# A change to a kernel

A Trainium2 kernel in raw Bass. Each change is traced through the code before it is run; then its result is given, and at the end why.

## The inputs

From the reference program:

~~~python
D_MODEL = 1024
BATCH = 1
SEQ = 128
DEPTH = 2
DEC_BATCH = 1
DEC_SEQ = 256
PAST_LEN = 128
GRID_W = 64
EPS = 1e-6
NEG_BIG = -1e30
ATTN_QBLK = 128
A_HEADS = 4
A_DIM = 32
ROPE_BASE = 10000.0
B_HEADS = 4
B_DK = 64
B_DV = 64
B_CHUNK = 32
C_HEADS = 4
C_DIM = 64
NA_WIN_H = 8
NA_WIN_W = 16
NA_QW = 16
NA_KW = NA_QW + NA_WIN_W
D_GROUPS = 4
D_GROUP_DIM = 64
A_W = A_HEADS * 2 * A_DIM
B_KW = B_HEADS * B_DK
B_VW = B_HEADS * B_DV
C_W = C_HEADS * C_DIM
D_W = D_GROUPS * D_GROUP_DIM
MIX_W = A_W + B_VW + C_W + D_W
PROJ_SPLITS = (A_W, A_W, A_W, B_KW, B_KW, B_KW, B_VW, B_VW, C_W, C_W, C_W, D_W)
PROJ_W = 3 * A_W + 3 * B_KW + 2 * B_VW + 3 * C_W + D_W
N_EXPERTS = 16
N_GROUPS = 4
TOP_K = 2
D_EXPERT = 512
kernel_name = "hybrid_dit_prefix_step"
_drawn_inputs = setup_inputs
def setup_inputs(seed: int = 0) -> dict:
    key = jax.random.key(seed)
    ks = jax.random.split(key, 26)
    f32 = jnp.float32
    nrm = lambda k, shape, s: jax.random.normal(k, shape, f32) * s
    return {
        "x_prompt": nrm(ks[0], (BATCH, SEQ, D_MODEL), 1.0),
        "x_sample": nrm(ks[1], (DEC_BATCH, DEC_SEQ, D_MODEL), 1.0),
        "cache_diff_k": nrm(ks[2], (DEC_BATCH, DEPTH, A_HEADS, PAST_LEN, 2 * A_DIM), 1.0),
        "cache_diff_v": nrm(ks[3], (DEC_BATCH, DEPTH, A_HEADS, PAST_LEN, 2 * A_DIM), 1.0),
        "cache_na_k": nrm(ks[4], (DEC_BATCH, DEPTH, C_HEADS, PAST_LEN, C_DIM), 1.0),
        "cache_na_v": nrm(ks[5], (DEC_BATCH, DEPTH, C_HEADS, PAST_LEN, C_DIM), 1.0),
        "state_hgrn": nrm(ks[6], (DEC_BATCH, DEPTH, 2, B_HEADS, B_DK, B_DV), 0.5),
        "c": nrm(ks[7], (DEC_BATCH, D_MODEL), 1.0),
        "c_ctx": nrm(ks[8], (D_MODEL,), 1.0),
        "norm1_g": 1.0 + nrm(ks[9], (DEPTH, D_MODEL), 0.05),
        "norm2_g": 1.0 + nrm(ks[10], (DEPTH, D_MODEL), 0.05),
        "ada_w": nrm(ks[11], (DEPTH, D_MODEL, 6 * D_MODEL), 0.5 * D_MODEL ** -0.5),
        "ada_b": nrm(ks[12], (DEPTH, 6 * D_MODEL), 0.02),
        "w_in": nrm(ks[13], (DEPTH, D_MODEL, PROJ_W), D_MODEL ** -0.5),
        "w_out": nrm(ks[14], (DEPTH, MIX_W, D_MODEL), MIX_W ** -0.5),
        "diff_lambda": nrm(ks[15], (DEPTH, 4, A_DIM), 0.1),
        "diff_subln_g": 1.0 + nrm(ks[16], (DEPTH, 2 * A_DIM), 0.05),
        "hgrn_lb_logits": nrm(ks[17], (DEPTH, 2, B_KW), 0.5),
        "hgrn_norm_g": 1.0 + nrm(ks[18], (DEPTH, B_DV), 0.05),
        "na_rpb": nrm(ks[19], (DEPTH, C_HEADS, 2 * NA_WIN_H - 1, 2 * NA_WIN_W - 1), 0.5),
        "router_w": nrm(ks[20], (D_MODEL, N_EXPERTS), D_MODEL ** -0.5),
        "router_b": nrm(ks[21], (N_EXPERTS,), 0.01),
        "moe_w_gate": nrm(ks[22], (DEPTH, N_EXPERTS, D_MODEL, D_EXPERT), D_MODEL ** -0.5),
        "moe_w_up": nrm(ks[23], (DEPTH, N_EXPERTS, D_MODEL, D_EXPERT), D_MODEL ** -0.5),
        "moe_w_down": nrm(ks[24], (DEPTH, N_EXPERTS, D_EXPERT, D_MODEL), D_EXPERT ** -0.5),
        "final_norm_g": 1.0 + nrm(ks[25], (D_MODEL,), 0.05),
    }
def setup_inputs(seed=0):
    import zlib
    import numpy as np
    out = dict(_drawn_inputs(seed))
    spreads = {}
    factors = {'state_hgrn': 8.0, 'hgrn_norm_g': 4.049}
    for name, (base, spread) in spreads.items():
        noise = np.random.default_rng([zlib.crc32(name.encode()), seed]).standard_normal(out[name].shape)
        drawn = base * np.exp(spread * noise) if base else spread * noise
        out[name] = __import__('jax').numpy.asarray(drawn.astype(out[name].dtype))
    for name, factor in factors.items():
        out[name] = (out[name] * factor).astype(out[name].dtype)
    return out
~~~

## The kernel

This version passes the check below. Parts that the changes do not touch are left out, as marked.

~~~python
import math
from contextlib import ExitStack
import numpy as np
import concourse.bass as bass
from concourse import mybir
F32 = mybir.dt.float32
U32 = mybir.dt.uint32
ALU = mybir.AluOpType
ACT = mybir.ActivationFunctionType
AX = mybir.AxisListType.X
P = 128
D = 1024
KC = D // P
L = 2
NT = 3
# ... lines 16 to 20 left out
NE = 16
FE = 512
FC = FE // P
BANKS = 8
# ... lines 25 to 34 left out
ADA_FIRST = [0, 1, 2, 3]
ADA_REST = list(range(4, 12))
WIN_ORDER = [2, 0, 1, 3, 4, 5]
EXP_PER_BODY = 4
CAP = 96
SMALL = 64
FIXED = 2
CAPS = [CAP, CAP, SMALL, CAP] + [SMALL, CAP, SMALL, CAP] * 2 + [SMALL] * 4
RANKS = NE - FIXED
NLARGE = CAPS[FIXED:].count(CAP)
RANK_OF = [CAPS[FIXED:at].count(CAPS[at]) + (0 if CAPS[at] == CAP else NLARGE) for at in range(FIXED, NE)]
# ... lines 46 to 49 left out
EJOBS = ["xt0", "xt1", "zt", "a", "dn0", "dn1", "u"]
NBODY = NE // EXP_PER_BODY
# ... lines 52 to 55 left out
def uses_before(kind, e):
    if kind == "gate_rows":
        return sum(1 if c == CAP else 2 for c in CAPS[:e])
    if kind == "small":
        return sum(c == SMALL for c in CAPS[:e])
    return sum(c == CAP for c in CAPS[:e]) if kind in LARGE_ONLY else e
def use_of(kind, i, es):
    if isinstance(i, int):
        return uses_before(kind, i * EXP_PER_BODY + es)
    per_body = uses_before(kind, 2 * EXP_PER_BODY) - uses_before(kind, EXP_PER_BODY)
    return i * per_body + (uses_before(kind, EXP_PER_BODY + es) - per_body)
def cap_of(i, es):
    return CAPS[i * EXP_PER_BODY + es] if isinstance(i, int) else CAPS[EXP_PER_BODY + es]
HELD = [4, None]
BETWEEN = [[(l, j) for j in ADA_REST] for l in range(L)]
AHEAD = [[(l + 1, j) for j in ADA_FIRST if l + 1 < L] for l in range(L)]
PRE = [[("ada", 0, j) for j in ADA_FIRST if l == 0] + [("win", l, j) for j in WIN_ORDER] + [("ada", m, j) for m, j in BETWEEN[l]]
       + [("wout", l, j) for j in range(2)] + [("ada", m, j) for m, j in AHEAD[l]] for l in range(L)]
# ... lines 74 to 81 left out
for l in range(L):
    for blk, slot in list(zip(PRE[l], MIX_SLOTS[l])) + [(("expert", l, q), expert_slot(q)) for q in range(3 * NE)]:
        BEFORE[blk] = LAST_IN.get(slot)
# ... lines 85 to 90 stand in the diff
for l in range(L):
    early = [("expert", l, q) for q in range(2)]
    ahead = PRE[l][len(PRE[l]) - len(AHEAD[l]):]
# ... lines 94 to 109 left out
def group(l, j):
    return MOD_ORDER.index((l, j)) // 4
def dense_jobs(l, what):
    kind = what[0]
    if kind in ("cq", "ck", "cvdu"):
# ... lines 115 to 121 left out
    if kind == "mod":
        return [("mod", group(*BETWEEN[l][what[1] - 1]))]
# ... lines 124 to 128 left out
def layer_jobs(l):
# ... lines 130 to 144 left out
    jobs += [("gbc", l, 0, s, b) for s in range(2) for b in range(2)] + [("mT", l, c) for c in (0, 1, 4, 5)]
    jobs += [("wo", l, 0, 0), ("wo", l, 1, 0)] + dense_jobs(l, ("mod", 8)) + [("mT", l, 2), ("mT", l, 3)]
    h2, hb = ([[(kind, l, t, b) for b in range(2)] for t in range(NT)] for kind in ("h2", "hb"))
    jobs += [("wo", l, 0, 1)] + h2[0] + [("wo", l, 1, 1)] + hb[0] + [("wo", l, 0, 2)] + h2[1] + [("wo", l, 1, 2)] + hb[1]
    jobs += [("rt", l, 0)] + h2[2] + [("lg", l), ("rt", l, 1)] + hb[2] + [("gbc", l, 1, s, b) for s in range(2) for b in range(2)]
    jobs += [("pos", l), ("cnt", l), ("lst", l)]
    return jobs
def place_jobs():
    place, n, uses = {}, 0, [0] * BANKS
    for l in range(L):
        for job in layer_jobs(l):
# ... lines 156 to 159 left out
        if AHEAD[l]:
            b = EJOBS.index("u")
            uses[b] += 1
            place[("mod", group(*AHEAD[l][-1]))] = (b, uses[b])
        for b, kind in enumerate(EJOBS):
# ... lines 165 to 169 left out
        for n_cm, kind in enumerate(("xt0", "xt1", "a", "u", "zt", "dn0")):
# ... lines 171 to 174 left out
def hybrid_step(nc, x_prompt, x_sample, cache_diff_k, cache_diff_v, cache_na_k, cache_na_v, state_hgrn, ada_w, ada_b,
# ... lines 176 to 179 left out
    with ExitStack() as ctx:
        def sb(name, shape, dt=F32):
            return ctx.enter_context(nc.sbuf_tensor(name, shape, dt))
        def sem(name):
            return ctx.enter_context(nc.semaphore(name))
# ... lines 185 to 190 left out
        bbuf = sb("bbuf", [P, 3852])
# ... lines 192 to 211 left out
        ps = ctx.enter_context(nc.psum_tensor("ps", [P, BANKS, 512], F32))
        def carve(buf, at, *shape):
            names = "abcde"[:len(shape)]
            v = buf[:, at:at + int(np.prod(shape))]
            if len(shape) == 1:
                return v
            return v.rearrange(f"p ({' '.join(names)}) -> p {' '.join(names)}", **dict(zip(names, shape)))
        def strided(v, offset, *dims):
            return bass.AP(v.tensor, v.offset + offset, [list(v.ap[0])] + [list(d) for d in dims])
# ... lines 221 to 231 left out
        htok = carve(big, 0, NT, D)
# ... lines 233 to 241 left out
        def hidden_half(t, b):
            return htok[:, t, :].rearrange("p (k q a) -> p q k a", k=KC, q=KC)[:, 4 * b:4 * b + 4]
        def by_row(v):
            return v.rearrange("p (q a k) -> p q k a", q=4, k=KC)
        yr = [carve(buf, 0, NT, D) for buf in (big, bbuf)]
        late = carve(bbuf, NT * D, NT, P)
        pick_diag = carve(kdT[:, :, :, :].rearrange("p a b c -> p (a b c)"), 0, len(PE_PICKS), P)
        fin = ring[:, SLOTS - 1, 0:D]
        gate_rows = [carve(bbuf, 2 * D, D), carve(big, 2 * NT * D, D)]
        junk = carve(big, 2 * NT * D, D)
        qT = carve(bbuf, 0, HP, T)
        kT = carve(bbuf, HP * T, 2, HP, T)
        C2 = carve(bbuf, 3 * HP * T, HP, NT, 258)
        inplace = carve(bbuf, 20 * P, 2 * NT, CAP)
        record = carve(bbuf, 20 * P + 2 * NT * CAP, 2 * NT, 3, NE)
        moved_lists = carve(bbuf, 0, RANKS, 3, RANKS)
        lists = carve(bbuf, 3 * RANKS * RANKS, 3 * NE)
        picked = carve(bbuf, 3 * RANKS * RANKS + 3 * NE, RANKS, 3)
# ... lines 260 to 265 left out
        prob = carve(slot3, 0, 2, 2, T)
        wT = carve(slot3, 4 * T, 2, T)
        aqT = carve(slot3, 6 * T, HP, T)
# ... lines 269 to 274 stand in the diff
            return carve(dbuf, 2 * D + at * KC * CAP, KC, cap)
        def turned_rows(p, cap):
            return p[:, 0:4 * CAP].rearrange("p (a b) -> p a b", a=4)[:, :, 0:cap]
# ... lines 278 to 281 left out
        rows2 = carve(dbuf, 2 * D + 2 * KC * CAP + FC * CAP, 512)
# ... lines 283 to 340 left out
        diag = carve(bbuf, 0, 4, 4, P)
        scaled = carve(bbuf, 16 * P, 512)
        logit, score, selv = rtr(NT, NE), rtr(NT, NE), rtr(NT, NE)
        eqv, oh1, oh2, rest, slotc = (rtr(NT * 4, 4) for _ in range(5))
        both, tmp3 = strided(oh1, 0, [NT * NE, 2], [NE, NT], [1, NE]), rtr(2, NT, NE)
# ... lines 346 to 362 left out
        full = [sem(f"bank{b}_filled") for b in range(BANKS)]
        free = [sem(f"bank{b}_read_out") for b in range(BANKS)]
        landed = [sem(f"slot{s}_landed") for s in range(ESLOTS)]
        d_x, d_const, d_par, d_row, d_out = (sem(n) for n in ("x_landed", "consts_landed", "params_landed", "rows_landed", "outputs_stored"))
        d_st, d_y = sem("scan_states_stored"), sem("y_stored")
# ... lines 368 to 374 stand in the diff
        s_sel, s_nov = (sem(n) for n in ("choices_ready", "overflow_count_ready"))
        s_order, s_perm, s_silu = (sem(n) for n in ("expert_order_ready", "ordered_lists_ready", "small_silu_ready"))
        s_late, d_init = sem("late_rows_known"), sem("expert_rows_first_written")
        s_fold, s_rows_out, s_grow = sem("late_rows_gated"), sem("expert_rows_gated"), sem("gates_of_rows_ready")
        sync_passed, pool_passed = sem("sync_passed"), sem("pool_passed")
        ov = [{k: sem(f"ov{l}_{k}") for k in ("weights_landed", "tensor", "vector", "scalar", "list_landed", "gathered", "stored",
# ... lines 381 to 385 left out
        d_cache, d_state, d_bias, d_fin = (sem(n) for n in ("cache_landed", "state_landed", "bias_landed", "final_gain_landed"))
        ch_dve, ch_act, ch_pool = (sem(n) for n in ("vector_step", "scalar_step", "pool_step"))
        s_expc, s_sc, s_lbl, s_lbe = (sem(n) for n in ("exp_c_ready", "silu_c_ready", "init_exponents_ready", "init_exps_ready"))
        s_ss, s_root = (sem(n) for n in ("sumsq_ready", "two_roots_ready"))
        s_xn = [sem(f"xnorm_ready{t}") for t in range(NT)]
        s_mod, s_e, s_f, s_lf = (sem(n) for n in ("modulation_ready", "exp_z_ready", "forget_ready", "log_forget_ready"))
        s_diff, s_dec, s_X = (sem(n) for n in ("exponents_ready", "decays_ready", "operands_ready"))
        s_rope, s_bias, s_mx, s_pr, s_w = (sem(n) for n in ("rope_done", "bias_masked", "neg_max_ready", "c_latent_probs_ready", "weights_ready"))
        s_pss, s_psd, s_post = (sem(n) for n in ("sub_meansq_ready", "sub_deviations_ready", "subnorm_ready"))
        s_rows, s_half, s_up = sem("modulation_blocks_read"), sem("up_halves_copied"), sem("up_halves_added")
        s_yh = sem("result_halves_copied")
        s_diag, s_sq, s_rstd = sem("gate_diagonals_ready"), sem("head_squares_ready"), sem("head_rstd_ready")
        s_x, s_rl, s_re, s_y = (sem(n) for n in ("residual_done", "logits_ready", "router_exp_ready", "result_ready"))
        def bank(job, i=0):
            b, nth = place[job]
            return b, nth + i
        def begin(pe, job, i=0):
            b, nth = bank(job, i)
            if place[job][1] > 1:
                pe.wait_ge(free[b], nth - 1)
            return ps[:, b, :]
        def place_of(job):
            return ps[:, bank(job)[0], :]
        def ready(eng, job, i=0):
            b, nth = bank(job, i)
            eng.wait_ge(full[b], nth)
            return ps[:, b, :]
        def moved(eng, job, i=0):
            b, nth = bank(job, i)
            eng.wait_ge(free[b], nth)
        def release(eng, ins, job, i=0):
            b, nth = bank(job, i)
# ... lines 418 to 446 left out
        def read_by(kind, e):
            if CAPS[e] == CAP:
# ... lines 449 to 455 left out
        def exponents(eng, step, l, u):
            t, hp = UNITS[u]
            c2, out = C2[:, hp, t, :], dec[u % 2]
            for n, m in enumerate(LEVELS):
                M, nb = 2 * m, P // (2 * m)
                ref = strided(c2, m, [129, 2], [M, nb], [0, m])
                right, left = (strided(c2, 1 + o_, [P, 2], [M, nb], [1, m]) for o_ in (m, 0))
                step(eng.tensor_tensor(strided(out, n * 2 * P + P + m, [-P, 2], [M, nb], [1, m]), right, ref, ALU.subtract))
                step(eng.tensor_tensor(strided(out, n * 2 * P, [P, 2], [M, nb], [1, m]), ref, left, ALU.subtract))
# ... lines 465 to 469 left out
            eng.tensor_copy(out[:, at + 4 * P:at + 4 * P + 2], strided(c2, 128, [129, 2])).then_inc(s_diff, 1)
# ... lines 471 to 474 left out
        def stored(eng, l, i, c):
            n = 16 * ((NE - LATE) // 2 * l + c // 2)
            if isinstance(i, int):
                if n + 16 * (EXP_PER_BODY // 2) * i > 0:
                    eng.wait_ge(d_sc[c % 2], n + 16 * (EXP_PER_BODY // 2) * i)
            else:
                eng.wait_ge(d_sc[c % 2], i * (16 * (EXP_PER_BODY // 2)) + n)
        block = ctx.enter_context(nc.Block())
        @block.sync
        def _(sp):
# ... lines 485 to 516 left out
            for l in range(L):
                for i_n, blk in enumerate(ISSUE[l]):
# ... lines 519 to 527 left out
                    elif kind == "expert":
                        if j == HELD[l]:
                            sp.wait_ge(d_g[0], 16 * (NE // 2 * l + 1))
# ... lines 531 to 560 left out
        def _(pool):
            n_pool = [0]
            def step(ins):
                n_pool[0] += 1
                ins.then_inc(ch_pool, 1)
                pool.wait_ge(ch_pool, n_pool[0])
# ... lines 567 to 577 left out
            for l in range(L):
# ... lines 579 to 597 left out
                for t in range(2):
# ... lines 599 to 601 left out
                    sn = ropes[:, t, :].unsqueeze(1).broadcast_to([P, 16, 16])
                    step(pool.tensor_tensor(rr[:, :, :, 0], pr[:, :, :, 1], sn, ALU.mult))
                    step(pool.tensor_tensor(rr[:, :, :, 1], pr[:, :, :, 0], sn, ALU.mult))
                    step(pool.tensor_tensor(v, v, ropec[:, t, :].unsqueeze(1).broadcast_to([P, 16, 32]), ALU.mult))
# ... lines 606 to 608 left out
                if l == 0:
                    for rows_, src in ((yrow[0:2 * P], x_prompt[0]), (yrow[2 * P:2 * T], x_sample[0])):
                        pool.dma_start(rows_.rearrange("(p k) d -> p k d", k=2),
                                       src.unsqueeze(1).broadcast_to([src.shape[0], 2, D])).then_inc(d_init, 16)
                    pool.dma_start(skew, rpb_pad.unsqueeze(1).broadcast_to([L * H * RPB_H, GRID_W, RPER])).then_inc(d_skew, 16)
# ... lines 614 to 632 left out
                pool.tensor_tensor(bv3, bv3, namask.unsqueeze(1).broadcast_to([P, 32, GRID_W]), ALU.add).then_inc(s_bias, 1)
# ... lines 634 to 646 left out
                for n, o_ in enumerate((oA, oB)):
# ... lines 648 to 657 left out
                    step(pool.tensor_tensor(heads, heads, rstd.unsqueeze(3).broadcast_to([P, NT, H, 64]), ALU.mult))
                    gain = gsub[:, n, l, :].unsqueeze(1).unsqueeze(1).broadcast_to([P, NT, H, 64])
# ... lines 660 to 664 left out
                pool.wait_ge(d_hrow, 16 * NT * (l + 1))
                pool.wait_ge(s_lst, 2 * l + 1)
                def gather(e):
# ... lines 668 to 674 stand in the diff
                pool.wait_ge(s_nov, l + 1)
                n_ov = pool.value_load(ovt[0:1, 0:1], min_val=0, max_val=MAXOV)
                with pool.If(n_ov > 0):
# ... lines 678 to 698 left out
                for e in range(NE + 1):
                    if e + 2 < NE:
                        ready(pool, ("xt1", l), e)
                        if e + 2 == FIXED:
                            pool.wait_ge(s_perm, l + 1)
                        gather(e + 2)
                    if l == 0 and e == 1:
                        pool.wait_ge(d_init, 32)
                    if 0 < e <= NE - LATE:
                        cap = CAPS[e - 1]
# ... lines 709 to 718 left out
        def _(act):
            n_act = [0]
            def step(ins):
                n_act[0] += 1
                ins.then_inc(ch_act, 1)
                act.wait_ge(ch_act, n_act[0])
# ... lines 725 to 743 left out
            def gate_copy(l, which):
                for s in range(2):
                    for b in range(2):
                        p = ready(act, ("gbc", l, which, s, b))
                        release(act, act.activation(gate[:, s, b * 512:(b + 1) * 512], p, ACT.Copy), ("gbc", l, which, s, b))
            def rows_out(q, rows=rows):
# ... lines 750 to 752 left out
                act.activation(rows, ps[:, MOD_BANK, :], ACT.Copy).then_inc(free[MOD_BANK], 1)
# ... lines 754 to 778 left out
            def hidden_rows(l, t):
                for b in range(2):
                    copy_out(hidden_half(t, b), ("hb", l, t, b), src=by_row)
                act.dma_start(hrow[t * P:(t + 1) * P], htok[:, t, :]).then_inc(d_hrow, 16)
# ... lines 783 to 789 left out
            for l in range(L):
# ... lines 791 to 922 left out
                act.wait_ge(s_lst, 2 * l + 2)
                def turned_out(e, at, cap):
                    p = ready(act, ("xt1", l), e)
                    release(act, act.activation(rows_turned(at, cap)[:, 4:8, :], turned_rows(p, cap), ACT.Copy), ("xt1", l), e)
                def expert(i, es, first=False, last=False, next_=True):
                    e = i * EXP_PER_BODY + es
                    if not last:
                        p = ready(act, ("a", l), e)
                        if not first:
# ... lines 932 to 937 left out
                    if not first and (last or next_):
                        p, cap = ready(act, ("zt", l), e - 1), cap_of(i, es - 1)
                        release(act, act.activation(last_products if last else products_turned(cap), turned_rows(p, cap), ACT.Copy), ("zt", l), e - 1)
                    if next_:
                        turned_out(e + 1, (es + 1) % 2, cap_of(i, es + 1))
# ... lines 943 to 945 left out
                    if not first and next_ and cap_of(i, es - 1) == CAP:
                        p = ready(act, ("dn0", l), e - 1)
                        stored(act, l, i, es - 1)
                        act.activation(ybuf[0:CAP, (es - 1) % 2, 0:512], p[0:CAP], ACT.Copy)
# ... lines 950 to 955 stand in the diff
                with act.If(n_ov > 0):
                    with act.Fori(0, n_ov) as r:
# ... lines 958 to 966 stand in the diff
                    for e in range(EXP_PER_BODY):
                        expert(i, e)
                for e in range(EXP_PER_BODY):
                    expert(NBODY - 1, e, next_=(e < EXP_PER_BODY - 1))
# ... lines 971 to 973 left out
        def _(dve):
            n_dve = [0]
            def step(ins):
                n_dve[0] += 1
                ins.then_inc(ch_dve, 1)
                dve.wait_ge(ch_dve, n_dve[0])
# ... lines 980 to 1012 left out
            def modulation(q):
                l, g = MOD_ORDER[4 * q][0], MOD_ORDER[4 * q][1] // 4
                p = ready(dve, ("mod", q))
                out = modv[:, l, 16 * g:16 * g + 16, :].rearrange("p (b c) s -> p b c s", b=4)
                b = par_ab[:, l, 16 * g:16 * g + 16].rearrange("p (b c) -> p b c", b=4).unsqueeze(3).broadcast_to([P, 4, 4, 2])
                release(dve, dve.tensor_tensor(out, p[:, 0:32].rearrange("p (c b s) -> p b c s", b=4, s=2), b, ALU.add), ("mod", q))
            def gate_diagonals(l, which):
                for n in range(4):
                    s, b = n // 2, n % 2
                    g = modv[:, l, (2 + 3 * which) * KC + 4 * b:(2 + 3 * which) * KC + 4 * b + 4, s:s + 1]
                    dve.tensor_tensor(diag[:, n, :, :], ident.unsqueeze(1).broadcast_to([P, 4, P]), g.broadcast_to([P, 4, P]),
                                      ALU.mult).then_inc(s_diag, 1)
                dve.wait_ge(s_diag, 8 * l + 4 * which + 4)
            def scales(l, which):
# ... lines 1027 to 1030 left out
                dve.tensor_tensor(a, a, g[:, l, :].unsqueeze(2).broadcast_to([P, KC, 2]), ALU.mult).then_inc(s_mod, 1)
# ... lines 1032 to 1065 left out
            def operands(l, u, levels):
                t, hp = UNITS[u]
                d_, q0, k0 = dec[u % 2], qT[:, hp, t * P:(t + 1) * P], kT[:, 0, hp, t * P:(t + 1) * P]
                if 0 in levels:
                    dve.wait_ge(s_dec, l * len(UNITS) + u + 1)
                    queries = strided(d_, P, [2 * P, NLEV], [1, P])
# ... lines 1072 to 1129 left out
            for l in range(L):
# ... lines 1131 to 1236 left out
                for u in range(NUNIT):
                    for g in range(PER_UNIT):
# ... lines 1239 to 1249 left out
                        for what in DENSE.get((u, g), []):
                            if what[0] == "mod":
                                modulation(group(*BETWEEN[l][what[1] - 1]))
# ... lines 1253 to 1260 left out
                modulation(group(*BETWEEN[l][-1]))
                p = ready(dve, ("mT", l, 2))
                release(dve, dve.tensor_copy(hT[:, 2, :], p[:, 0:T]), ("mT", l, 2))
                for s in range(2):
                    for b in range(2):
                        moved(dve, ("gbc", l, 0, s, b))
# ... lines 1267 to 1291 left out
                step(dve.tensor_tensor(selv, score, rbias[:, :].unsqueeze(1).broadcast_to([P, NT, NE]), ALU.add))
                sg = selv.rearrange("p t (g e) -> p (t g) e", e=4)
                rankb = rank.unsqueeze(1).broadcast_to([P, NT * 4, 4])
                def first_max(one_hot, values, best, n):
                    rb = rank.unsqueeze(1).broadcast_to([P, n, 4])
                    step(dve.tensor_reduce(best, values, AX, ALU.max))
                    step(dve.tensor_tensor(eqv[:, 0:n, :], values, best.unsqueeze(2).broadcast_to([P, n, 4]), ALU.is_equal))
                    step(dve.tensor_tensor(eqv[:, 0:n, :], eqv[:, 0:n, :], rb, ALU.mult))
                    step(dve.tensor_reduce(gsel[:, 0:n], eqv[:, 0:n, :], AX, ALU.max))
                    step(dve.tensor_tensor(one_hot, eqv[:, 0:n, :], gsel[:, 0:n].unsqueeze(2).broadcast_to([P, n, 4]), ALU.is_equal))
                first_max(oh1, sg, m1, NT * 4)
                step(dve.scalar_tensor_tensor(out=rest, in0=oh1, scalar=-1e30, in1=sg, op0=ALU.mult, op1=ALU.add))
# ... lines 1304 to 1307 left out
                v = strided(oh1, 0, [NT * NE, 2], [4, NT * 4], [1, 4])
                step(dve.tensor_tensor(v, v, strided(g4, 0, [0, 2], [1, NT * 4], [0, 4]), ALU.mult))
                picks = [oh.rearrange("p (t g) e -> p t (g e)", g=4) for oh in (oh1, oh2)]
# ... lines 1311 to 1315 left out
                step(dve.tensor_tensor(gates, gates, den.unsqueeze(2).broadcast_to([P, NT, NE]), ALU.mult))
                step(dve.tensor_tensor(record[:, :, 0:2, :], strided(oh1, 0, [NE, 2 * NT], [0, 2], [1, NE]),
                                       known.unsqueeze(3).broadcast_to([P, 2 * NT, 2, NE]), ALU.mult))
                step(dve.tensor_tensor(strided(record, 2 * NE, [3 * NE * NT, 2], [3 * NE, NT], [1, NE]), both,
                                       gates.unsqueeze(1).broadcast_to([P, 2, NT, NE]), ALU.mult))
                p = ready(dve, ("pos", l))
                step(dve.tensor_tensor(tmp3, both, p[:, 0:NT * NE].rearrange("p (t e) -> p t e", t=NT)
                                       .unsqueeze(1).broadcast_to([P, 2, NT, NE]), ALU.mult))
# ... lines 1324 to 1329 stand in the diff
                release(dve, dve.tensor_copy(cnt, p[:, 0:NE]), ("cnt", l))
                step(dve.scalar_tensor_tensor(out=key, in0=cnt[:, FIXED:NE], scalar=float(NE), in1=eidx[:, FIXED:NE], op0=ALU.mult, op1=ALU.subtract))
                step(dve.tensor_tensor(above, key.unsqueeze(1).broadcast_to([P, RANKS, RANKS]), key.unsqueeze(2).broadcast_to([P, RANKS, RANKS]),
# ... lines 1333 to 1336 left out
                dve.tensor_scalar(lst[0:CAP, 0:FIXED, 0], p[0:CAP, 0:FIXED], float(EMPTY), None, ALU.add).then_inc(s_lst, 1)
# ... lines 1338 to 1346 left out
                dve.tensor_copy(lst[0:CAP, 0:FIXED, 2].bitcast(F32), lists[0:CAP, 2 * NE:2 * NE + FIXED]).then_inc(s_lst, 1)
                def in_order():
                    step(dve.tensor_tensor(perm, rank_at.unsqueeze(2).broadcast_to([P, RANKS, RANKS]),
                                           erank[:, FIXED:NE].unsqueeze(1).broadcast_to([P, RANKS, RANKS]), ALU.is_equal))
                    step(dve.tensor_tensor(above, perm, eidx[:, FIXED:NE].unsqueeze(1).broadcast_to([P, RANKS, RANKS]), ALU.mult))
                    step(dve.tensor_reduce(order, above, AX, ALU.add))
                    dve.tensor_copy(ordt[0:1, :], order[0:1, :]).then_inc(s_order, 1)
                    step(dve.tensor_tensor(moved_lists[0:CAP], strided(lists[0:CAP], FIXED, [0, RANKS], [NE, 3], [1, RANKS]),
                                           strided(perm[0:CAP], 0, [RANKS, RANKS], [0, 3], [1, RANKS]), ALU.mult))
# ... lines 1356 to 1359 left out
                def turned_out(e, at, cap):
                    p = ready(dve, ("xt0", l), e)
                    release(dve, dve.tensor_copy(rows_turned(at, cap)[:, 0:4, :], turned_rows(p, cap)), ("xt0", l), e)
                def rows_out(i, es):
                    e, cap, y = i * EXP_PER_BODY + es, cap_of(i, es), ybuf[:, es % 2, :]
# ... lines 1365 to 1382 left out
                def expert(i, es, first=False, next_=True):
                    e = i * EXP_PER_BODY + es
                    if next_:
                        turned_out(e + 1, (es + 1) % 2, cap_of(i, es + 1))
# ... lines 1387 to 1406 left out
                    if not first and next_:
                        rows_out(i, es - 1)
                def gate_rows_of(i, es, buf, crossed=False):
                    e, cap = i * EXP_PER_BODY + es, cap_of(i, es)
# ... lines 1411 to 1414 left out
                                                 in1=gate[r, 0, c], op0=ALU.mult, op1=ALU.add).then_inc(s_grow, 1)
                    dve.wait_ge(s_grow, use_of("gate_rows", i, es) + (uses_before("gate_rows", NE) * l + len(parts)))
                for s in range(2):
# ... lines 1418 to 1423 stand in the diff
                with dve.If(n_ov > 0):
                    n_own = [0]
                    def own(ins):
# ... lines 1427 to 1430 left out
                    own(dve.tensor_reduce(payf[:, :, :, 2].rearrange("p t k -> p k t"),
                                           strided(record, 2 * NE, [3 * NE * NT, 2], [3 * NE, NT], [1, NE]), AX, ALU.add))
                    own(dve.tensor_tensor(tmp3, both, posn.unsqueeze(1).broadcast_to([P, 2, NT, NE]), ALU.mult))
# ... lines 1434 to 1436 left out
                    rb = ridx.unsqueeze(2).broadcast_to([P, MAXOV, NE])
                    def over_experts(v):
                        return v.unsqueeze(1).broadcast_to([P, MAXOV, NE])
# ... lines 1440 to 1454 left out
                    dve.wait_ge(o_["table_ready"], 1)
                    with dve.Fori(0, n_ov) as r:
                        def sub(ins, n):
# ... lines 1458 to 1464 stand in the diff
                                                     in1=in_rows(ps[:, 3, :])[0:CAP],
                                                     op0=ALU.mult, op1=ALU.mult), 2)
                        dve.wait_ge(o_["tensor"], 4 * r + 3)
                        sub(dve.tensor_copy(zTg.rearrange("p a b -> p (a b)"), ps[:, 4, 0:FC * CAP]), 3)
# ... lines 1469 to 1472 left out
                                                 in1=gate[0:CAP, 0, :], op0=ALU.mult, op1=ALU.add).then_inc(o_["gate_step"], 1)
                        dve.wait_ge(o_["gate_step"], 2 * r + 2)
                        dve.wait_ge(o_["tensor"], 4 * r + 4)
# ... lines 1476 to 1489 stand in the diff
                step(dve.scalar_tensor_tensor(out=kept, in0=place6, scalar=float(CAPS[-1]), in1=kept, op0=ALU.is_lt, op1=ALU.mult))
                dve.tensor_scalar(kept, kept, -1.0, 1.0, ALU.mult, ALU.add).then_inc(s_late, 1)
# ... lines 1492 to 1496 left out
                        apart(dve.tensor_scalar(tokf[SMALL * j:SMALL * (j + 1), t:t + 1], lst[0:SMALL, NE - LATE + j, 0:1],
                                                -float(P * t), None, ALU.add))
# ... lines 1499 to 1504 stand in the diff
                    for e in range(EXP_PER_BODY):
                        expert(i, e)
# ... lines 1507 to 1534 left out
                for e in range(EXP_PER_BODY):
                    expert(NBODY - 1, e, next_=(e < EXP_PER_BODY - 1))
                if AHEAD[l]:
                    scales(l + 1, 0)
                for j in range(LATE):
                    gate_rows_of(NBODY - 1, EXP_PER_BODY - LATE + j, gate_rows[1], crossed=(j == 1))
# ... lines 1541 to 1552 left out
        def _(pe):
# ... lines 1554 to 1557 left out
            def fill(ins, job, i=0):
                ins.then_inc(full[bank(job, i)[0]], 1)
            def matmuls(out, pairs):
                for n, (a, b) in enumerate(pairs):
                    ins = pe.matmul(out, a, b, start=(n == 0), stop=(n == len(pairs) - 1))
                return ins
            def keep_running(n, b=MOD_BANK):
                for _ in range(n):
                    pe.matmul(ps[:, b, :], ident, dftl[:, 0, :], start=True, stop=True)
            def mod_rows(l, j):
                w, q, b = slot(l, "ada", j).rearrange("p k n -> p (k n)"), group(l, j), j % 4
                if b == 0 and q:
                    pe.wait_ge(free[MOD_BANK], q)
                for k in range(2):
                    for n in range(4):
                        c = 32 * n
                        ins = pe.matmul(ps[c:c + 32, MOD_BANK, :], scp[:, 2 * b + k, :], w[:, 2048 * k + 512 * n:2048 * k + 512 * (n + 1)],
                                        start=(b == 0 and k == 0), stop=(b == 3 and k == 1), tile_position=(0, c))
                ins.then_inc(s_rows, 1)
            def mod_turn(q, rows=rows):
                job = ("mod", q)
                p = begin(pe, job)
                pe.wait_ge(free[MOD_BANK], q + 1)
                for c in range(4):
                    ins = pe.matmul(p[:, 8 * c:8 * c + 8], rows[:, c * P:(c + 1) * P], fold, start=True, stop=True)
                fill(ins, job)
            def gate_spread(l, which):
                for n in range(4):
                    job = ("gbc", l, which, n // 2, n % 2)
                    p = begin(pe, job)
                    pe.wait_ge(s_diag, 8 * l + 4 * which + n + 1)
                    fill(pe.matmul(p, ones, diag[:, n, :, :].rearrange("p a b -> p (a b)"), start=True, stop=True), job)
            def transposes(job, srcs):
                p = begin(pe, job)
                for n, s in enumerate(srcs):
                    ins = pe.transpose(p[:, n * P:(n + 1) * P], s, ident)
                fill(ins, job)
# ... lines 1595 to 1599 left out
            def hidden_by_tile(n):
# ... lines 1601 to 1604 left out
                for k in range(MOD_BANK):
                    early.append(begin(pe, ("hT", n, k)))
# ... lines 1607 to 1625 left out
            for l in range(L):
# ... lines 1627 to 1729 left out
                def grams(u, g):
# ... lines 1731 to 1733 left out
                    banks = [begin(pe, job) for job, _ in halves]
# ... lines 1735 to 1822 left out
                for b in range(2):
                    early.append(begin(pe, ("wo", l, b, 0)))
# ... lines 1825 to 1831 left out
                for b in range(2):
                    fill(projected(b, 0, early[b], WO_ORDER[6:8]), ("wo", l, b, 0))
                def wout(b, t):
                    fill(projected(b, t, begin(pe, ("wo", l, b, t)), WO_ORDER), ("wo", l, b, t))
# ... lines 1836 to 1839 left out
                def hidden_back(t):
                    for b in range(2):
                        moved(pe, ("h2", l, t, b))
                    for b in range(2):
                        transposes(("hb", l, t, b), [h2T[:, k, t * P:(t + 1) * P] for k in range(4 * b, 4 * b + 4)])
                def route(n, a, b):
                    job = ("rt", l, n)
                    p = begin(pe, job)
# ... lines 1848 to 1851 left out
                    fill(ins, job)
# ... lines 1853 to 1862 left out
                for blk in AHEAD[l][0:1]:
                    mod_rows(*blk)
                if not AHEAD[l]:
                    keep_running(2)
                hidden_tile(2)
                lg = begin(pe, ("lg", l))
# ... lines 1869 to 1875 left out
                fill(pe.matmul(lg[:, 2 * NE:3 * NE], logT[:, 2 * P:T], fold16, start=True, stop=True), ("lg", l))
                hidden_back(2)
                for blk in AHEAD[l][1:2]:
# ... lines 1879 to 1881 left out
                p = begin(pe, job)
# ... lines 1883 to 1886 left out
                fill(pe.matmul(p[:, 2 * NE:NT * NE], ones, sel[:, 0:NE], start=False, stop=True), job)
                job = ("cnt", l)
                p = begin(pe, job)
# ... lines 1890 to 1898 stand in the diff
                    p = begin(pe, (kind, l), e)
                    for n, s in enumerate(srcs):
# ... lines 1901 to 1907 stand in the diff
                    return pe.matmul(p[QT * g:QT * (g + 1), :], a, w, start=start, stop=stop, tile_position=(0, QT * g))
                def expert(i, es, first=False, last=False, next_=True):
                    e = i * EXP_PER_BODY + es
                    def block(kind, back, kc):
# ... lines 1912 to 1914 left out
                        else:
                            blk = ("expert", l, 3 * (EXP_PER_BODY + es) + {"a": -1, "u": 0, "dn1": 1}[kind])
                            per_body = 3 * EXP_PER_BODY // ESLOTS
                            pe.wait_ge(landed[SLOT_OF[blk]], i * (16 * per_body) + 16 * (NTH[blk] - per_body))
                        return slot_of(SLOT_OF[blk]).rearrange("p (k n) -> p k n", k=kc)
                    if not last:
                        for b in range(2):
                            moved(pe, (f"xt{b}", l), e)
                        large = cap_of(i, es) == CAP
                        h = rows_turned(es % 2, cap_of(i, es))
                        wg = block("a", 0, KC)
                        wu = block("u", 0, KC)
                        p = begin(pe, ("a", l), e)
                        for k in range(KC):
                            for g in range(4):
                                third = min(g, 2) if large else g % 2
# ... lines 1931 to 1936 stand in the diff
                    if not first and not last:
                        turn_products(es - 1)
                    if next_:
                        turn_rows(i, es + 1)
                    if not last and large:
                        n_u = use_of("u", i, es)
                        p = begin(pe, ("u", l), n_u)
                        for k in range(KC // 2):
                            for g in range(4):
                                third, kk = g % 2, k + (KC // 2) * (g // 2)
                                ins = quarter(p, g, h[:, kk, QT * third:QT * (third + 1)], wu[:, kk, :], k == 0, k == KC // 2 - 1)
                        fill(ins, ("u", l), n_u)
                    if not first:
# ... lines 1950 to 1954 left out
                        p = begin(pe, *job)
# ... lines 1956 to 1961 left out
                        fill(ins, *job)
                    if not first and before_large:
                        n_dn = use_of("dn1", i, es - 1)
                        p = begin(pe, ("dn1", l), n_dn)
# ... lines 1966 to 1969 left out
                        fill(ins, ("dn1", l), n_dn)
                o_ = ov[l]
                pe.wait_ge(s_nov, l + 1)
# ... lines 1973 to 1979 stand in the diff
                        pe.wait_ge(o_["gathered"], 16 * r + 16)
                        for k in range(KC):
                            ins = pe.transpose(ps[:, k // 4, (k % 4) * CAP:(k % 4 + 1) * CAP], xov[0:CAP, k * P:(k + 1) * P], ident[0:CAP, 0:CAP])
                        ins.then_inc(o_["tensor"], 1)
                        pe.wait_ge(o_["vector"], 4 * r + 1)
# ... lines 1985 to 1992 stand in the diff
                        ins.then_inc(o_["tensor"], 1)
                        pe.wait_ge(o_["vector"], 4 * r + 3)
                        for b in range(2):
                            ins = matmuls(ps[0:CAP, 5 + b, :], [(zTg[:, f, :], wd[:, f, b * 512:(b + 1) * 512]) for f in range(FC)])
# ... lines 1997 to 2007 stand in the diff
                    for e in range(EXP_PER_BODY):
                        expert(i, e)
                for e in range(EXP_PER_BODY):
                    expert(NBODY - 1, e, next_=(e < EXP_PER_BODY - 1))
                expert(NBODY, 0, last=True, next_=False)
                keep_running(2)
                pe.wait_ge(s_fold, l + 1)
                for t in range(NT):
                    on_pe = [(n, k) for n, (tt, k) in enumerate(PE_PICKS) if tt == t]
                    for b in range(2):
                        job = ("cm", l, t, b)
                        p = begin(pe, job)
# ... lines 2020 to 2022 left out
                        if not on_pe:
                            fill(ins, job)
                    for n, k in on_pe:
                        pe.wait_ge(d_yr[t][k], 16 * (l + 1))
                        for b in range(2):
                            job = ("cm", l, t, b)
                            fill(pe.matmul(place_of(job), pick_diag[:, n, :], yr[k][:, t, b * 512:(b + 1) * 512], start=False, stop=True), job)
                if l < L - 1:
                    keep_running(4)
# ... lines 2032 to 2059 left out
    parts.append(np.tile(np.arange(P, dtype=np.float64), (P, 1)))
# ... lines 2061 to 2108 left out
~~~

## The check

Each version is built for the chip and then run in the instruction-level simulator with its race detector on. The run must end, and the outputs must be finite and agree with the reference within bounds. A version can fail by a data race, a semaphore race, a deadlock, NaN or inf, wrong values, a read of memory that it has not written, or a refusal by the build. The simulator fills memory that was never written with NaN and refuses most reads of bytes that still belong to an earlier tile.

## Change 1, to the kernel above

~~~diff
--- before.py
+++ after.py
@@ -85,6 +85,7 @@
         SLOT_OF[blk], NTH[blk], LAST_IN[slot] = slot, NTH.get(LAST_IN.get(slot), 0) + 1, blk
 MOD_ORDER = [(0, j) for j in ADA_FIRST] + [blk for l in range(L) for blk in BETWEEN[l] + AHEAD[l]]
 MOD_BANK = 7
+IN_PLACE = [not AHEAD[l] for l in range(L)]
 assert all(j % 4 == n % 4 for n, (_, j) in enumerate(MOD_ORDER))
 assert 3 * NE % ESLOTS == 0 and 3 * EXP_PER_BODY % ESLOTS == 0
 ISSUE = []
@@ -269,6 +270,7 @@
         akT = carve(slot3, 8 * T, HP, 4 * P)
         squares = carve(mprod[:, :, :].rearrange("p a b -> p (a b)"), 0, NT, 256)
         xg = carve(dbuf, 0, 2, D)
+        first_rows = carve(bbuf, 8 * P, 2 * NT, CAP)
         hTg = carve(dbuf, 2 * D, 2, KC, CAP)
         zTg = carve(dbuf, 2 * D + 2 * KC * CAP, FC, CAP)
         def rows_turned(at, cap):
@@ -368,7 +370,7 @@
         d_tabs, d_nk = sem("masks_and_records_landed"), sem("new_keys_stored")
         d_skew = sem("skew_rows_written")
         d_hrow = sem("hidden_rows_stored")
-        s_inpl, s_lst = sem("slot_columns_ready"), sem("slot_lists_ready")
+        s_inpl, s_lst, s_first = sem("slot_columns_ready"), sem("slot_lists_ready"), sem("first_rows_known")
         d_yr = [[sem(f"expert_rows_landed{t}_{k}") for k in range(2)] for t in range(NT)]
         d_g = [sem(f"gathered{i}") for i in range(2)]
         d_sc = [sem(f"expert_rows_stored{i}") for i in range(2)]
@@ -668,7 +670,8 @@
                     cap = CAPS[e]
                     pool.indirect_dma_start(xg[0:cap, e % 2, :], None, hrow, bass.IndirectOffsetOnAxis(lst[0:cap, e, 0:1], 0),
                                             bounds_check=T - 1, oob_is_err=False).then_inc(d_g[e % 2], 16)
-                gather(0)
+                if not IN_PLACE[l]:
+                    gather(0)
                 gather(1)
                 pool.wait_ge(s_lst, 2 * l + 2)
                 o_ = ov[l]
@@ -950,6 +953,8 @@
                         release(act, act.activation(ybuf[2 * QT:CAP, (es - 1) % 2, 512:1024], p[CAP:P], ACT.Copy), ("dn0", l), e - 1)
                     if last:
                         act.activation(rneg[:, 0, :], eps, ACT.Sqrt)
+                if IN_PLACE[l]:
+                    turned_out(0, 0, CAPS[0])
                 o_ = ov[l]
                 act.wait_ge(s_nov, l + 1)
                 n_ov = act.value_load(ovt[0:1, 0:1], min_val=0, max_val=MAXOV)
@@ -958,9 +963,10 @@
                         act.wait_ge(o_["tensor"], 4 * r + 2)
                         act.activation(sS[0:CAP], ps[0:CAP, 2, :], ACT.Silu).then_inc(o_["scalar"], 1)
                         act.wait_ge(o_["stored"], 16 * r + 16)
+                if not IN_PLACE[l]:
+                    turned_out(0, 0, CAPS[0])
                 if AHEAD[l]:
                     rows_out(group(*AHEAD[l][-1]), rows2)
-                turned_out(0, 0, CAPS[0])
                 for e in range(EXP_PER_BODY):
                     expert(0, e, first=(e == 0))
                 with act.Fori(1, NBODY - 1) as i:
@@ -1324,6 +1330,13 @@
                 step(dve.tensor_reduce(place6, tmp3.rearrange("p k t e -> p (k t) e"), AX, ALU.add))
                 dve.tensor_tensor(inplace, places[:, 0:CAP].unsqueeze(1).broadcast_to([P, 2 * NT, CAP]),
                                   place6.unsqueeze(2).broadcast_to([P, 2 * NT, CAP]), ALU.is_equal).then_inc(s_inpl, 1)
+                if IN_PLACE[l]:
+                    dve.wait_ge(s_inpl, l + 1)
+                    for s in range(2):
+                        for b in range(2):
+                            moved(dve, ("gbc", l, 1, s, b))
+                    step(dve.tensor_tensor(first_rows, inplace, strided(oh1, 0, [NE, 2 * NT]).unsqueeze(2).broadcast_to([P, 2 * NT, CAP]), ALU.mult))
+                    dve.tensor_tensor(first_rows[:, 0:NT, :], first_rows[:, 0:NT, :], first_rows[:, NT:2 * NT, :], ALU.add).then_inc(s_first, 1)
                 release(dve, dve.tensor_tensor(posn, p[:, 0:NT * NE].rearrange("p (t e) -> p t e", t=NT),
                                        erow.unsqueeze(1).broadcast_to([P, NT, NE]), ALU.add), ("pos", l))
                 p = ready(dve, ("cnt", l))
@@ -1418,6 +1431,8 @@
                     for b in range(2):
                         moved(dve, ("gbc", l, 1, s, b))
                 step(dve.tensor_tensor(gate[:, 1, :], gate[:, 1, :], gate[:, 0, :], ALU.subtract))
+                if IN_PLACE[l]:
+                    turned_out(0, 0, CAPS[0])
                 o_ = ov[l]
                 dve.wait_ge(s_nov, l + 1)
                 n_ov = dve.value_load(ovt[0:1, 0:1], min_val=0, max_val=MAXOV)
@@ -1458,7 +1473,7 @@
                             ins.then_inc(o_["vector"], 1)
                             dve.wait_ge(o_["vector"], 4 * r + n)
                         dve.wait_ge(o_["tensor"], 4 * r + 1)
-                        sub(dve.tensor_copy(hTg[:, 0, :, :].rearrange("p (a b) c -> p a (b c)", a=2), ps[:, 0:2, 0:4 * CAP]), 1)
+                        sub(dve.tensor_copy(hTg[:, 1, :, :].rearrange("p (a b) c -> p a (b c)", a=2), ps[:, 0:2, 0:4 * CAP]), 1)
                         dve.wait_ge(o_["tensor"], 4 * r + 2)
                         dve.wait_ge(o_["scalar"], r + 1)
                         sub(dve.scalar_tensor_tensor(out=by_chunk(zb)[0:CAP], in0=in_rows(sS)[0:CAP], scalar=lsto[0:CAP, 2:3].bitcast(F32),
@@ -1476,14 +1491,13 @@
                         sub(dve.tensor_tensor(ybuf[0:CAP, 0, :], ps[0:CAP, 5:7, :].rearrange("p a b -> p (a b)"), gate_rows[0][0:CAP], ALU.mult), 4)
                         dve.wait_ge(o_["stored"], 16 * r + 16)
                 dve.wait_ge(s_lst, 2 * l + 2)
-                turned_out(0, 0, CAPS[0])
+                if not IN_PLACE[l]:
+                    turned_out(0, 0, CAPS[0])
                 in_order()
                 apart(dve.tensor_scalar(sample_row[0:CAP], lst[0:CAP, :, 0], float(P), None, ALU.is_ge))
                 for r in (slice(0, SMALL), slice(SMALL, P)):
                     apart(dve.tensor_scalar(sample_half[r], lst[0:SMALL, :, 0], float(P), None, ALU.is_ge))
                 settled()
-                if AHEAD[l]:
-                    modulation(group(*AHEAD[l][-1]))
                 step(dve.tensor_scalar(is_late, erank, float(RANKS - LATE), None, ALU.is_ge))
                 step(dve.tensor_tensor(tmp3, both, is_late.unsqueeze(1).unsqueeze(1).broadcast_to([P, 2, NT, NE]), ALU.mult))
                 step(dve.tensor_reduce(kept, tmp3.rearrange("p k t e -> p (k t) e"), AX, ALU.add))
@@ -1499,6 +1513,8 @@
                 settled()
                 step(dve.tensor_tensor(late, places.unsqueeze(1).broadcast_to([P, NT, P]), tokf.unsqueeze(2).broadcast_to([P, NT, P]),
                                        ALU.is_equal))
+                if AHEAD[l]:
+                    modulation(group(*AHEAD[l][-1]))
                 for e in range(EXP_PER_BODY):
                     expert(0, e, first=(e == 0))
                 with dve.Fori(1, NBODY - 1) as i:
@@ -1890,9 +1906,21 @@
                 fill(matmuls(p[:, 0:NE], [(ones, selm[:, b, :]) for b in range(NT)]), job)
                 job = ("lst", l)
                 p = begin(pe, job)
+                keep_running(1, bank(job)[0])
                 pe.wait_ge(s_inpl, l + 1)
                 fill(matmuls(p[0:CAP, 0:3 * NE], [(inplace[:, n, :], record[:, n, :, :].rearrange("p v e -> p (v e)"))
                                                   for n in range(2 * NT)]), job)
+                if IN_PLACE[l]:
+                    for t in range(NT):
+                        for b in range(2):
+                            moved(pe, ("hb", l, t, b))
+                    banks = [begin(pe, (f"xt{b}", l)) for b in range(2)]
+                    pe.wait_ge(s_first, l + 1)
+                    for k in range(KC):
+                        out = banks[k // 4][:, (k % 4) * CAP:(k % 4 + 1) * CAP]
+                        ins = matmuls(out, [(htok[:, t, k * P:(k + 1) * P], first_rows[:, t, :]) for t in range(NT)])
+                        if k % 4 == 3:
+                            fill(ins, (f"xt{k // 4}", l))
                 for blk in AHEAD[l][2:]:
                     mod_rows(*blk)
                 def turn(kind, e, srcs):
@@ -1901,7 +1929,8 @@
                         ins = pe.transpose(p[:, n * CAP:(n + 1) * CAP], s, ident[0:CAP, 0:CAP])
                     fill(ins, (kind, l), e)
                 def turn_rows(i, es):
-                    pe.wait_ge(d_g[es % 2], i * (16 * EXP_PER_BODY // 2) + 16 * (NE // 2 * l + es // 2 + 1))
+                    skipped = 1 if IN_PLACE[l] and es % 2 == 0 else 0
+                    pe.wait_ge(d_g[es % 2], i * (16 * EXP_PER_BODY // 2) + 16 * (NE // 2 * l + es // 2 + 1 - skipped))
                     for b in range(2):
                         turn(f"xt{b}", i * EXP_PER_BODY + es, [xg[0:CAP, es % 2, k * P:(k + 1) * P] for k in range(4 * b, 4 * b + 4)])
                 def quarter(p, g, a, w, start, stop):
@@ -1931,6 +1960,8 @@
                                 w = wu if (g == 3 if large else g < 2) else wg
                                 ins = quarter(p, g, h[:, k, QT * third:QT * (third + 1)], w[:, k, :], k == 0, k == KC - 1)
                         fill(ins, ("a", l), e)
+                    if first and AHEAD[l]:
+                        mod_turn(group(*AHEAD[l][-1]), rows2)
                     def turn_products(es):
                         moved(pe, *product_of(l, i, es))
                         turn("zt", i * EXP_PER_BODY + es, [zb[0:CAP, f * P:(f + 1) * P] for f in range(FC)])
@@ -1973,7 +2004,7 @@
                 n_ov = pe.value_load(ovt[0:1, 0:1], min_val=0, max_val=MAXOV)
                 with pe.If(n_ov > 0):
                     for kind in EJOBS:
-                        later = 1 if AHEAD[l] and kind == "u" else 0
+                        later = 1 if AHEAD[l] and kind == "u" else -1 if IN_PLACE[l] and kind in ("xt0", "xt1") else 0
                         if place[(kind, l)][1] - 1 - later > 0:
                             pe.wait_ge(free[place[(kind, l)][0]], place[(kind, l)][1] - 1 - later)
                     with pe.Fori(0, n_ov) as r:
@@ -1985,8 +2016,8 @@
                         pe.wait_ge(o_["weights_landed"], 48 * r + 48)
                         wg, wu = (ring[:, q, :].rearrange("p (k n) -> p k n", k=KC) for q in range(2))
                         wd = ring[:, 2, :].rearrange("p (k n) -> p k n", k=FC)
-                        matmuls(ps[0:CAP, 2, :], [(hTg[:, 0, k, :], wg[:, k, :]) for k in range(KC)])
-                        matmuls(ps[0:CAP, 3, :], [(hTg[:, 0, k, :], wu[:, k, :]) for k in range(KC)]).then_inc(o_["tensor"], 1)
+                        matmuls(ps[0:CAP, 2, :], [(hTg[:, 1, k, :], wg[:, k, :]) for k in range(KC)])
+                        matmuls(ps[0:CAP, 3, :], [(hTg[:, 1, k, :], wu[:, k, :]) for k in range(KC)]).then_inc(o_["tensor"], 1)
                         pe.wait_ge(o_["vector"], 4 * r + 2)
                         for f in range(FC):
                             ins = pe.transpose(ps[:, 4, f * CAP:(f + 1) * CAP], zb[0:CAP, f * P:(f + 1) * P], ident[0:CAP, 0:CAP])
@@ -1997,11 +2028,8 @@
                         ins.then_inc(o_["tensor"], 1)
                         pe.wait_ge(o_["vector"], 4 * r + 4)
                     pe.wait_ge(o_["blocks_again"], 48)
-                if not AHEAD[l]:
-                    keep_running(4)
-                turn_rows(0, 0)
-                if AHEAD[l]:
-                    mod_turn(group(*AHEAD[l][-1]), rows2)
+                if not IN_PLACE[l]:
+                    turn_rows(0, 0)
                 for e in range(EXP_PER_BODY):
                     expert(0, e, first=(e == 0))
                 with pe.Fori(1, NBODY - 1) as i:
~~~

### Trace

1. The hunks, in the diff's order.
- `IN_PLACE` is a new list over the layers.
- `first_rows` is a new view of `bbuf`, columns 1024 to 1599.
- `s_first` is a new semaphore.
- Pool: `gather(0)`, which writes `xg[:, 0]` and increments `d_g[0]`, becomes conditional.
- ACT: `turned_out(0, 0, ...)` moves before the overflow block for in-place layers, and before `rows_out(..., rows2)` otherwise.
- DVE: two multiply and add instructions build `first_rows` and increment `s_first`. `turned_out` moves, the overflow copy goes to `hTg[:, 1]`, and `modulation` moves after `late`.
- PE: one `keep_running` goes into the `lst` bank. In-place matmuls fill xt0 and xt1. The `d_g` counts in `turn_rows` change, and `mod_turn` moves into `expert`.
- PE, overflow part: the bank waits change by `later`, and the matmuls read `hTg[:, 1]`. The `keep_running(4)` before the experts goes, and `turn_rows(0, 0)` becomes conditional.

2. Which layers are in place? `AHEAD = [[(l + 1, j) for j in ADA_FIRST if l + 1 < L] for l in range(L)]` with L = 2. For l = 0 the condition 1 < 2 holds, so the list is (1,0) to (1,3). For l = 1 the condition 2 < 2 fails, so the list is empty. `IN_PLACE` is therefore [False, True].

3. `first_rows` space: 8·128 = 1024 and 6·96 = 576, so it ends at 1600. `diag` spans 0 to 2047, `inplace` 2560 to 3135 and `record` 3136 to 3423. The only printed view still in use there is `diag`. Does PE still read `diag` when DVE overwrites it? DVE first runs `moved(dve, ("gbc", l, 1, s, b))` for all four, and those banks are released only after the matmuls that read `diag` have finished. `moved_lists`, `lists` and `picked` end at 3·196 + 48 + 42 = 678, below 1024. This closes on the printed views.

4. Values of `first_rows`: `strided(oh1, 0, [NE, 2 * NT])` takes the elements at 0, 16, ..., 80. These are expert 0's column for both picks and three tiles, provided oh1 and oh2 are adjacent, as `both` already assumes. The shape after `unsqueeze(2)` is [P, 6, 1] and broadcasts to [P, 6, 96]. `inplace` is complete by `dve.wait_ge(s_inpl, l + 1)`, since s_inpl rises once in every layer. The product is a `step`, so the add that follows reads finished data. The selection is right.

5. Feature order in the in-place matmul: `hidden_half` and `by_row` store feature f at block f % 8, position f // 8 of `htok`. `hrow` is a copy of those rows, so `htok[:, t, k*P:(k+1)*P]` holds the same columns as the gathered `xg[:, k*P:(k+1)*P]`. The output per k is [128, 96] at column (k % 4)·96, which ends at 384 within a bank. `moved(pe, ("hb", l, t, b))` orders ACT's writes of `htok` before the reads.

6. The wait and increment for `first_rows`. The increment is `...first_rows[:, NT:2 * NT, :], ALU.add).then_inc(s_first, 1)` under DVE's `if IN_PLACE[l]:`. The wait is `pe.wait_ge(s_first, l + 1)` under PE's `if IN_PLACE[l]:`.
- l = 0: both sides are skipped, and s_first stays 0.
- l = 1: DVE increments once, so s_first is 1. PE waits for l + 1 = 2.

Could another increment supply the second unit? The semaphore is created by this diff, and the diff holds one increment, outside any loop but the layer loop. The neighbouring `s_inpl` fits l + 1 because its increment is unconditional. `s_first` is not incremented in layer 0, so its maximum over the whole run is 1. PE never passes this wait.

7. Consequences in layer 1: PE never fills xt0 or xt1 for expert 0. DVE stops at `turned_out(0, 0, CAPS[0])`, on `full` of xt0's bank. ACT stops at the same call on xt1. Pool stops at the latest at `ready(pool, ("xt1", l), e)` with e = 0. No engine can raise s_first again, because DVE has passed its only increment.

8. The `d_g` counts: layer 0 makes 8 even gathers. In layer 1, expert 2 is the ninth, and `turn_rows(0, 2)` waits 16·(8 + 1 + 1 − 1) = 144 = 16·9. For expert 4 (i = 1, es = 0) the wait is 32 + 128 = 160 = 16·10. The last even one, expert 14 (i = 3, es = 2), waits 96 + 144 = 240 = 16·15, and 15 gathers will have been made. `HELD[0]` waits for 16, which layer 0's `gather(0)` supplies, and `HELD[1]` is None. These counts agree.

9. Overflow block: with `later` = −1 the wait is for `free` at the xt job's own number, so banks 0 and 1 are reused only after expert 0's rows are copied out. `rows_turned(0, ...)` is `hTg`'s half 0, and the overflow copy and matmuls now use half 1. These fit together.

10. Layer 0, the moved `mod_turn`: PE fills "a" of expert 0, then waits for `free[MOD_BANK]`. ACT raises it in `rows_out` before its `expert(0, 0)`. DVE's `modulation` follows its own `turned_out(0, 0)`, so PE has what it needs before "a". PE's `u` job comes after `mod_turn`, and its `begin` waits for the modulation release. No cycle appears.

11. Does ACT overwrite `rows2` (`dbuf` 3968 to 4479) now that "a" is filled before `mod_turn` reads it? That depends on where ACT's Silu output lies, and the line placing it is left out. It stays an open possibility of a race and is not a finding.

12. `keep_running(1, bank(job)[0])` writes the `lst` bank after `begin`, with start=True. The real group follows on the same engine and also starts with a start flag, so its columns are overwritten. PE matmuls complete in program order, as the Trainium skill's TensorE page states. This closes.

13. Weighing: the unmatched `s_first` wait is certain on every schedule, with or without overflow. The `rows2` question would come earlier, in layer 0, but nothing printed supports it. The forecast is that layer 0 runs through and layer 1 hangs, with PE waiting for s_first = 2 while the value stays at 1.

Verdict before the run: it deadlocks (chance of passing: 2 in 100).

### Result

The version deadlocked.

~~~text
DeadlockException: Deadlock detected!
simulate(): machine quiescent with 42 timeline(s) still parked — deadlock:
  core 0 I-10314: parked on SemWait { wait: SyncWait { sync_type: semaphore, id: 135, ant_name: Some("first_rows_known"), wait_mode: sem_ge_imm, wait_value: Some(2), wait_reg: None }, receive_overhead_ns: 29 }
  core 0 I-1682: parked on SemWait { wait: SyncWait { sync_type: semaphore, id: 101, ant_name: Some("bank1_filled"), wait_mode: sem_ge_imm, wait_value: Some(77), wait_reg: None }, receive_overhead_ns: 8 }
  core 0 I-3211: parked on SemWait { wait: SyncWait { sync_type: semaphore, id: 101, ant_name: Some("bank1_filled"), wait_mode: sem_ge_imm, wait_value: Some(77), wait_reg: None }, receive_overhead_ns: 8 }
[cut]
~~~

## Why change 1 failed

Another version passed the same check. Against the failing version:

~~~diff
--- before.py
+++ after.py
@@ -1915,7 +1915,7 @@
                         for b in range(2):
                             moved(pe, ("hb", l, t, b))
                     banks = [begin(pe, (f"xt{b}", l)) for b in range(2)]
-                    pe.wait_ge(s_first, l + 1)
+                    pe.wait_ge(s_first, sum(IN_PLACE[:l + 1]))
                     for k in range(KC):
                         out = banks[k // 4][:, (k % 4) * CAP:(k % 4 + 1) * CAP]
                         ins = matmuls(out, [(htok[:, t, k * P:(k + 1) * P], first_rows[:, t, :]) for t in range(NT)])
~~~

In raw Bass a `wait_ge` passes only once the semaphore has reached its value; that rule comes from the code and the message. `IN_PLACE = [not AHEAD[l] for l in range(L)]` gives [False, True]. The only increment of `s_first`, `ALU.add).then_inc(s_first, 1)`, stands under `if IN_PLACE[l]:`, so layer 0 adds nothing and layer 1 adds 1. PE, in layer 1, executes `pe.wait_ge(s_first, l + 1)`, which asks for 2. The message prints exactly this: I-10314 is parked on `first_rows_known` with `wait_value: Some(2)`.

The matmuls behind the wait never run, so `fill(ins, (f"xt{k // 4}", l))` never fires. I-1682 and I-3211, parked on `bank1_filled` at 77, are likely the ACT and Pool waits for xt1 of expert 0; the message names no engine.

The repair, `sum(IN_PLACE[:l + 1])`, counts only layers that increment: False + True = 1 in layer 1. It still makes PE wait for DVE's finished add, so it cures the fault. A chip would hang too, since no instruction can supply the second unit; the Trainium skill's "Debugging Trainium Hangs" lists an unsatisfiable semaphore wait as a usual cause. A chip run was not run.

The trace in hindsight. The forecast was right and for the real cause. Step 6 decided it: one increment in layer 1, none in layer 0, against a wait for 2. Step 7 followed the blocked fills, and the `bank1_filled` entries fit it. The recounts hold: `first_rows` ends at 1600, the small views at 678, and the `d_g` waits are 144, 160 and 240. Step 11 rested on a left-out line, the place of ACT's Silu output. The passing version keeps that order of `mod_turn`, so its pass settles the doubt for the simulator only. The same pass covers the overlap of step 3 and the moved `modulation` of step 10; whether the overflow block of step 9 was entered is not shown.

To carry over. When a change adds a semaphore that is incremented only in some layers, count its increments up to each wait by hand; a target of `l + 1` copied from an unconditional neighbour such as `s_inpl` fits only if every layer up to that wait increments.
